# A change to a kernel

A Trainium2 kernel in Tile. Each change is traced through the code before it is run; then its result is given, and at the end why.

## The inputs

From the reference program:

~~~python
D_MODEL = 1024
BATCH = 1
SEQ = 512
DEPTH = 2
M_HEADS = 4
M_HEAD_DIM = 128
M_WIDTH = M_HEADS * M_HEAD_DIM
M_CONV = 4
M_CHUNK = 128
M_INIT = -1e30
ROPE_DIM = 64
ROPE_THETA = 10000.0
S_HEADS = 8
S_HEAD_DIM = ROPE_DIM
S_WIDTH = S_HEADS * S_HEAD_DIM
S_KV_RANK = 256
IDX_HEADS = 4
IDX_DIM = ROPE_DIM
IDX_TOPK_MAX = 256
S_QBLOCK = 64
DA_HEADS = 4
DA_HEAD_DIM = ROPE_DIM
DA_V_DIM = 2 * DA_HEAD_DIM
DA_WIDTH = DA_HEADS * DA_V_DIM
DA_QBLOCK = 128
N_BRANCH = 3
BRANCH_WIDTH = 512
FF_DIM = ((8 * D_MODEL + 3 * 256 - 1) // (3 * 256)) * 256
EPS = 1e-6
_SEG_SIZES = (
    2 * M_WIDTH,
    M_WIDTH,
    M_WIDTH,
    2 * M_HEADS,
    S_WIDTH,
    S_KV_RANK,
    IDX_HEADS * IDX_DIM,
    IDX_DIM,
    IDX_HEADS,
    2 * DA_HEADS * DA_HEAD_DIM,
    2 * DA_HEADS * DA_HEAD_DIM,
    DA_WIDTH,
    N_BRANCH * D_MODEL,
)
IN_COLS = sum(_SEG_SIZES)
EXPAND = 2
D_INNER = EXPAND * D_MODEL
NEG = -1e30
A_WIDTH = D_INNER // 2
POOL_SIZES = (2, 4, 8, 16)
B_GROUPS = 4
def setup_inputs(seed=0):
    out = dict(first_inputs(seed))
    for name, value in second_inputs(seed + 1).items():
        if name != "x":
            out[name + "_2"] = value
    return out
def setup_inputs(seed=0):
    import zlib
    import numpy as np
    out = dict(_drawn_inputs(seed))
    spreads = {}
    factors = {'b_gate': 6.873,
     'mlstm_conv_b': 3.14,
     'mlstm_norm_g': 5.177,
     'dsa_kv_norm_g': 8.0,
     'dsa_q_norm_g': 8.0,
     'dsa_k_norm_g': 8.0,
     'diff_q_norm_g': 4.37,
     'diff_k_norm_g': 4.245,
     'diff_lambda': 4.205,
     'diff_out_norm_g': 3.55,
     'even_norm_2': 7.877,
     'even_pool_scale_2': 8.0,
     'even_bs_2': 8.0,
     'odd_norm_2': 8.0}
    for name, (base, spread) in spreads.items():
        noise = np.random.default_rng([zlib.crc32(name.encode()), seed]).standard_normal(out[name].shape)
        drawn = base * np.exp(spread * noise) if base else spread * noise
        out[name] = __import__('jax').numpy.asarray(drawn.astype(out[name].dtype))
    for name, factor in factors.items():
        out[name] = (out[name] * factor).astype(out[name].dtype)
    return out
~~~

## The kernel

This version passes the check below. Parts that the changes do not touch are left out, as marked.

~~~python
import math
from contextlib import ExitStack
import concourse.bass as bass
import concourse.tile as tile
from concourse import mybir
from concourse._compat import with_exitstack
from concourse.masks import make_identity
FT = mybir.dt.float32
FR = mybir.dt.float32r
AF = mybir.ActivationFunctionType
OP = mybir.AluOpType
AX = mybir.AxisListType
P = 128
D = 1024
T = 512
NT = T // P
KD = D // P
# ... lines 18 to 21 left out
C_MQK, C_MV, C_MO, C_IF, C_SQ, C_CKV, C_IK, C_DQ, C_DK, C_DV, C_G = (
    0, 1024, 1536, 2048, 2056, 2568, 3080, 3148, 3660, 4172, 4684)
SLOTS = 8
NDIL = 3
DILS = (1, 4, 16)
POOLS = (2, 4, 8, 16)
class Net:
    def __init__(self, ctx, tc, ins, out, dumps=None):
        self.tc, self.nc, self.ins, self.out = tc, tc.nc, ins, out
        self.dumps = dumps or {}
        self.n = 0
        pool = lambda name, **kw: ctx.enter_context(tc.tile_pool(name=name, bufs=1, **kw))
        self.cp = pool("cp")
        self.wp = pool("wp")
        self.sp = pool("sp")
        self.tp = pool("tp")
        self.pp = pool("pp", space=bass.MemoryType.PSUM)
        self.dp = pool("dp", space=bass.MemoryType.DRAM)
    def tile(self, pool, shape, tag, bufs, dt=FT):
# ... lines 41 to 51 stand in the diff
        return self.tile(self.tp, (P, n), "small", 40)
    def ps(self, tag="g", shape=(P, T)):
        return self.tile(self.pp, shape, tag, {"g": 4, "s": 2, "t": 2}[tag])
    def dump(self, name, ap):
        if name in self.dumps:
# ... lines 57 to 63 stand in the diff
            lo = self.tile(self.wp, (P, a, b), "wlo", 4, FR)
            f = lambda t: t.rearrange("p a b -> p (a b)")
# ... lines 66 to 68 left out
    def units(self, w, r0, nk, c0, n):
        step = max(1, 1024 // n)
        out = []
        for k in range(0, nk, step):
            kn = min(step, nk - k)
            src = w[r0 + k * P:r0 + (k + kn) * P, c0:c0 + n].rearrange("(k p) n -> p k n", p=P)
            hi, lo = self.unit(src, kn, n)
            out += [(hi[:, j, :], lo[:, j, :]) for j in range(kn)]
        return out
    def gemm(self, x, w, n, evac, side, tail):
        nc = self.nc
        nk = len(w)
        no = NT if side == "A" else n // P
        wide = n if side == "A" else T
        ps = [self.ps("g") for _ in range(no)]
        def step(k, o):
            xh, xl = x[k]
            wh, wl = w[k]
            s = slice(o * P, (o + 1) * P)
            if side == "A":
                ops = ((xh[:, s], wh), (xh[:, s], wl), (xl[:, s], wh))
            else:
                ops = ((wh[:, s], xh), (wh[:, s], xl), (wl[:, s], xh))
            for j, (a, b) in enumerate(ops):
                nc.tensor.matmul(ps[o][:, :wide], a, b, start=(k == 0 and j == 0), stop=(k == nk - 1 and j == 2))
        for k in range(nk - tail):
            for o in range(no):
                step(k, o)
# ... lines 97 to 103 stand in the diff
    def rstd(self, ss, n, count):
        nc = self.nc
        ms = self.small(n)
        nc.vector.tensor_scalar(ms, ss, 1.0 / count, EPS, op0=OP.mult, op1=OP.add)
        r = self.small(n)
# ... lines 109 to 120 stand in the diff
    def transpose4(self, srcs):
        tr = self.ps("t")
        for j, s in enumerate(srcs):
            self.nc.tensor.transpose(tr[:, j * P:(j + 1) * P], s, self.ident)
        return tr
    def setup(self):
        nc, ins = self.nc, self.ins
        cp = self.cp
# ... lines 129 to 132 left out
        self.xd = [ins["x"][0, i * P:(i + 1) * P, :] for i in range(NT)]
# ... lines 134 to 140 stand in the diff
        self.xT = [(self.xh[:, k, :], self.xl[:, k, :]) for k in range(KD)]
        self.master = cp.tile([P, T], FT, name="master")
        nc.gpsimd.memset(self.master, 0.0)
        self.tri = self.master[:, 3 * P:]
        nc.gpsimd.affine_select(self.tri, self.tri, pattern=[[-1, P]], compare_op=OP.is_ge, fill=NEG,
                                base=0, channel_multiplier=1)
# ... lines 147 to 152 left out
        self.last = cp.tile([P, P], FT, name="last")
        nc.gpsimd.memset(self.last, 0.0)
        nc.gpsimd.affine_select(self.last, self.last, pattern=[[0, P]], compare_op=OP.not_equal, fill=1.0,
# ... lines 156 to 163 stand in the diff
        xn = [self.tmp(), self.tmp()]
        ss = self.small(2)
# ... lines 166 to 174 left out
    def norm(self, g1d):
        gb = self.s4((P, D))
        self.bcast_load(gb, g1d)
        for i in range(NT):
            xn = self.normed(i, gb)
            for hf in range(2):
                tr = self.transpose4([xn[hf][:, j * P:(j + 1) * P] for j in range(4)])
                tr3 = tr.rearrange("p (k t) -> p k t", t=P)
                ks, ts = slice(hf * 4, hf * 4 + 4), slice(i * P, (i + 1) * P)
                self.split(self.xh[:, ks, ts], self.xl[:, ks, ts], tr3)
    @staticmethod
    def swapped(ap3):
# ... lines 187 to 210 stand in the diff
        self.bcast_load(g, g1d)
        nc.vector.tensor_mul(c, self.rc, g[:, None, :].to_broadcast([P, NT, 64]))
        for a, b in ((0, 32), (32, 0)):
# ... lines 214 to 221 stand in the diff
    def scores(self, ps, w, q, k, ts):
        nc = self.nc
        nc.tensor.matmul(ps[:, :w], q[0][:, ts], k[0][:, :w], start=True, stop=False)
        nc.tensor.matmul(ps[:, :w], q[0][:, ts], k[1][:, :w], start=False, stop=False)
# ... lines 226 to 232 stand in the diff
        return s
    def probs_T(self, p, w, dst):
        nc = self.nc
        tr = self.ps("t")
        for j in range(w // P):
            nc.tensor.transpose(tr[:, j * P:(j + 1) * P], p[:, j * P:(j + 1) * P], self.ident)
# ... lines 239 to 245 stand in the diff
            for h in range(4):
                ps = self.ps("s")
# ... lines 248 to 254 stand in the diff
                else:
                    nc.vector.scalar_tensor_tensor(wk, r[:, :w], iw[:, i, h:h + 1], wk, op0=OP.mult, op1=OP.add)
# ... lines 257 to 302 stand in the diff
                pr = []
                for c in range(2):
                    hp = slice(c * 64, c * 64 + 64)
# ... lines 306 to 309 left out
                r = self.small(2)
                nc.vector.reciprocal(r, tot)
# ... lines 312 to 322 stand in the diff
                ss = self.small(1)
                nc.scalar.activation(sq, y[:, i, :], AF.Square, accum_out=ss)
# ... lines 325 to 328 left out
    def lam(self, lam2d, li):
# ... lines 330 to 337 left out
        nc.vector.reduce_sum(s, pr, axis=AX.X)
        nc.scalar.activation(s, s, AF.Exp)
        out = self.tile(self.tp, (P, 1), "lamn", 1)
# ... lines 341 to 347 stand in the diff
        nc.scalar.copy(z[:, 3:3 + T], ps)
        y = self.tmp()
        nc.vector.tensor_scalar(y, z[:, 0:T], cw[:, 0, j:j + 1], cb[:, j:j + 1], op0=OP.mult, op1=OP.add)
        for a in range(1, 4):
# ... lines 352 to 358 stand in the diff
        S = (P, NT, 4)
# ... lines 360 to 362 left out
        nc.scalar.activation(e, a, AF.Exp, scale=-1.0)
# ... lines 364 to 374 left out
        ps = self.ps("t")
        nc.tensor.matmul(ps[:, :16], self.upto, lf.rearrange("p a b -> p (a b)"), start=True, stop=True)
        b = self.tile(self.tp, S, "gb2", 2)
        c = self.tile(self.tp, S, "gb2", 2)
# ... lines 379 to 385 stand in the diff
        nc.vector.memset(mp, NEG)
        C = None
# ... lines 388 to 399 stand in the diff
            nc.vector.reduce_max(mm[:, 0:4], dm, axis=AX.X)
# ... lines 401 to 412 left out
            nc.vector.tensor_scalar(e[:, 12:16], mm[:, 4:8], -1.0, None, op0=OP.mult)
# ... lines 414 to 438 stand in the diff
                    nc.vector.tensor_add(den[:, h:h + 1], den[:, h:h + 1], it[:, P:P + 1])
                else:
# ... lines 441 to 449 stand in the diff
                    else:
                        nc.vector.scalar_tensor_tensor(newC[:, h, :], C[:, h, :], e[:, 4 + h:5 + h], cp[:, :P + 1],
                                                       op0=OP.mult, op1=OP.add)
                sq = self.tile(self.tp, (P, P), "sq", 2)
# ... lines 454 to 462 left out
            r = self.rstd(ss, 4, P)
# ... lines 464 to 470 stand in the diff
            for pr in range(2):
                hi, lo = yT.pairs[pr]
                self.split(hi[:, :, ts], lo[:, :, ts], tr3[:, pr * 2:pr * 2 + 2, :])
    def chunks(self, n):
        out = Chunks()
        for a in range(0, n, 2):
            w = min(2, n - a)
            hi, lo = self.s4((P, w, T), FR), self.s4((P, w, T), FR)
# ... lines 479 to 497 stand in the diff
        w = ins["w_in"][li]
        self.norm(ins["norm_mix_g"][li])
        cgs, sgs = self.lay((P, 4, NT, 64)), self.lay((P, 4, NT, 64))
        cs = {n: self.rope_gains(ins[f"{n}_norm_g"][li], cgs[:, j], sgs[:, j])
              for j, n in enumerate(("dsa_q", "dsa_k", "diff_q", "diff_k"))}
        gkv = self.tile(self.tp, (P, 256), "gkv", 1)
        self.bcast_load(gkv, ins["dsa_kv_norm_g"][li])
        gout = self.tile(self.tp, (P, P), "gout", 1)
        self.bcast_load(gout, ins["diff_out_norm_g"][li])
        lamn, keep = self.lam(ins["diff_lambda"][li], li)
        nc.vector.tensor_scalar(gout, gout, keep, None, op0=OP.mult)
        gm2 = self.tile(self.tp, (P, T), "gm2", 1)
        self.bcast_load(gm2, ins["mlstm_norm_g"][li].rearrange("h d -> (h d)"))
        nc.vector.tensor_scalar(gm2, gm2, 0.5, None, op0=OP.mult)
        ifb = self.tile(self.tp, (P, 8), "ifb", 1)
        self.bcast_load(ifb, ins["mlstm_gate_b"][li])
        bg = self.tile(self.tp, (P, 24), "bg", 1)
        self.columns(ins["b_gate"][li].rearrange("(j p) -> j p", p=P), 24, bg)
        nc.vector.tensor_scalar(bg, bg, 0.5, None, op0=OP.mult)
        cw = self.tile(self.tp, (P, 4, 8), "cw", 1)
        self.columns(ins["mlstm_conv_w"][li].rearrange("a (j p) -> (a j) p", p=P), 32, cw.rearrange("p a j -> p (a j)"))
        cb = self.tile(self.tp, (P, 8), "cb", 1)
        self.columns(ins["mlstm_conv_b"][li].rearrange("(j p) -> j p", p=P), 8, cb)
        ckvT = self.chunks(2)
        iqs = [self.s4((P, 2, T), FR) for _ in range(2)]
        ck_hi, ck_lo = ckvT.pairs[0]
        def evac(i, ps):
            ts = slice(i * P, (i + 1) * P)
            sq = self.tmp()
            ss = self.small(1)
            nc.scalar.activation(sq[:, :256], ps[:, :256], AF.Square, accum_out=ss)
            r = self.rstd(ss, 1, 256)
            nat = self.tmp((P, 4, P))
            nc.vector.scalar_tensor_tensor(nat[:, 0:2, :].rearrange("p a b -> p (a b)"), ps[:, :256], r, gkv,
                                           op0=OP.mult, op1=OP.mult)
            self.rope(nat[:, 2:4, :].rearrange("p a (b d) -> p (a b) d", d=64),
                      ps[:, 256:].rearrange("p (h d) -> p h d", d=64), self.rc[:, i, :], self.rs[:, i, :], 4)
            tr = self.transpose4([nat[:, j, :] for j in range(4)]).rearrange("p (a t) -> p a t", t=P)
            self.split(ck_hi[:, :, ts], ck_lo[:, :, ts], tr[:, 0:2, :])
            for pr in range(2):
                self.split(iqs[pr][:, 0, ts], iqs[pr][:, 1, ts], tr[:, 2 + pr, :])
        self.gemm(self.xT, self.units(w, 0, KD, C_CKV, T), T, evac, "A", KD)
        iks = self.s4((P, 2, T), FR)
        iw = self.tile(self.tp, (P, NT, 4), "iw", 1)
        gt = self.tile(self.tp, (P, NT, 8), "gt", 1)
        uw = self.tile(self.wp, (P, KD, 76), "wraw", 2)
        nc.sync.dma_start(uw[:, :, 0:68], w[:, C_IK:C_IK + 68].rearrange("(k p) n -> p k n", p=P))
        nc.sync.dma_start(uw[:, :, 68:76], w[:, C_IF:C_IF + 8].rearrange("(k p) n -> p k n", p=P))
        uh = self.tile(self.wp, (P, KD, 76), "whi", 4, FR)
        ul = self.tile(self.wp, (P, KD, 76), "wlo", 4, FR)
        self.split(uh, ul, uw)
        def evac(i, ps):
            ts = slice(i * P, (i + 1) * P)
            nat = self.tmp((P, 2, 64))
            self.rope(nat[:, 0:1, :], ps[:, None, 0:64], self.rc[:, i, :], self.rs[:, i, :], 1)
            nc.vector.tensor_copy(nat[:, 1, :], nat[:, 0, :])
            nc.vector.tensor_scalar(iw[:, i, :], ps[:, 64:68], 0.0625, None, op0=OP.mult)
            nc.vector.tensor_add(gt[:, i, :], ps[:, 68:76], ifb)
            tr = self.ps("t")
            nc.tensor.transpose(tr[:, :P], nat.rearrange("p a b -> p (a b)"), self.ident)
# ... lines 558 to 630 stand in the diff
                sg = [None] * gn
                def evac_g(o, ps):
                    th = self.tmp()
# ... lines 634 to 636 left out
                def evac_u(o, ps):
                    nc.vector.tensor_mul(sg[o], sg[o], ps)
                    self.split(*hT[g0 + o], sg[o])
# ... lines 640 to 646 stand in the diff
        out = self.chunks(KD) if last else None
        for g in range(2):
            th = [None] * 4
            def evac_g(o, ps):
                th[o] = self.tmp()
                j = br * KD + g * 4 + o
                nc.scalar.activation(th[o], ps, AF.Tanh, bias=bg[:, j:j + 1], scale=0.5)
            def evac_b(o, ps):
                j = g * 4 + o
                first = self.acc[j] is None
                if first:
                    if j % 2 == 0:
                        self.acct = self.s4()
                    self.acc[j] = self.acct[:, j % 2, :]
                t = self.acc[j] if first else th[o]
                nc.vector.scalar_tensor_tensor(t, th[o], 1.0, ps, op0=OP.add, op1=OP.mult)
                if not first:
                    nc.vector.tensor_add(self.acc[j], self.acc[j], t)
                if last:
                    self.split(*out[j], self.acc[j])
            self.gemm(self.xT, self.units(ins["w_in"][li], 0, KD, C_G + br * D + g * T, T), T, evac_g, "B", 4)
            self.gemm(y, self.units(ins["w_branch"][li, br], 0, 4, g * T, T), T, evac_b, "B", 4)
        return out
    def even(self):
        nc, ins = self.nc, self.ins
        w = ins["even_w_in_2"][0]
        self.norm(ins["even_norm_2"][0])
        A = D
        v = [self.s4((P, A)) for _ in range(NT)]
        for half in range(2):
            def evac(i, ps):
                nc.scalar.copy(v[i][:, half * T:(half + 1) * T], ps)
# ... lines 679 to 685 stand in the diff
        bsb = self.lay((P, 4, P))
        self.bcast_load(bsb.rearrange("p g t -> p (g t)"), ins["even_bs_2"][0].rearrange("g t -> (g t)"))
        psc = self.tile(self.tp, (P, 8), "cb", 1)
        self.columns(ins["even_pool_scale_2"][0].rearrange("(j p) -> j p", p=P), 8, psc)
        inv = self.tile(self.tp, (P, 4, 16), "cw", 1)
# ... lines 691 to 695 left out
        for g in range(2):
            um = [None] * 4
            def evac_u(o, ps):
# ... lines 699 to 705 left out
                nc.vector.tensor_add(um[o].rearrange("p (n t) -> p n t", t=P), mx.rearrange("p (n t) -> p n t", t=P),
# ... lines 707 to 719 stand in the diff
            sg = [None] * 4
            def evac_a(o, ps):
                grp = g * 2 + o // 2
                win = POOLS[grp]
                pad = 16
                a = self.tile(self.tp, (P, T + pad), "pad", 2)
                nc.vector.memset(a[:, :pad], 0.0)
# ... lines 727 to 733 stand in the diff
                    cur, st = nx, st * 2
# ... lines 735 to 756 left out
    def odd(self):
        nc, ins = self.nc, self.ins
        w = ins["odd_w_in_2"][0]
# ... lines 760 to 766 stand in the diff
        offs = (0, 256, 256 + T)
        for sl in range(SLOTS):
            bias = self.lay((P, 256 + 2 * T))
            for g in range(NDIL):
                slope = float(2.0 ** (-8.0 * (g * SLOTS + sl + 1) / (NDIL * SLOTS)))
                c = slice(offs[g], offs[g + 1] if g < 2 else None)
                nc.vector.tensor_scalar(bias[:, c], dist[:, c], -slope / scale, None, op0=OP.mult)
            qk = [[None] * 3, [None] * 3]
            for part in range(2):
                st = [self.s4((P, 2, T), FR) for _ in range(NDIL)]
                def evac(o, ps):
# ... lines 778 to 785 stand in the diff
            sg = self.tmp()
            def evac_gc(o, ps):
# ... lines 788 to 794 stand in the diff
                ss = []
                for g in range(NDIL):
                    j0 = max(0, i - 1) if g == 0 else 0
                    wd = (i + 1 - j0) * P
                    bs = bias[:, (256 - wd if g == 0 else offs[g] + T - wd):(256 if g == 0 else offs[g] + T)]
# ... lines 800 to 816 stand in the diff
                                         start=(g == 0 and j == 0), stop=(g == 2 and j == wd // P - 1))
                t1 = self.small(1)
                nc.vector.reduce_sum(t1, tot, axis=AX.X)
                nc.vector.reciprocal(t1, t1)
                nc.scalar.activation(yn[:, i, :], yp[:, :P], AF.Copy, scale=t1)
# ... lines 822 to 828 stand in the diff
                     cw[:, 0:3, :].rearrange("p a j -> p (a j)"))
        y = self.chunks(8)
        for g in range(2):
# ... lines 832 to 835 left out
            def evac_x(o, ps):
                z = self.tile(self.tp, (P, T + 16), "pad", 2)
# ... lines 838 to 842 left out
                for a in range(1, 3):
                    nc.vector.scalar_tensor_tensor(t, z[:, a:a + T], cw[:, a, j:j + 1], t, op0=OP.mult, op1=OP.add)
# ... lines 845 to 851 stand in the diff
                self.split(*y[g * 4 + o], t)
# ... lines 853 to 856 left out
    def slot_units(self, w, part, sl):
        out = []
        for k in range(0, KD, 2):
            c0 = part * NDIL * D + sl * P
# ... lines 861 to 867 stand in the diff
                hi = self.tile(self.wp, (P, 2, 3 * P), "whi", 4, FR)
# ... lines 869 to 883 left out
class Chunks(list):
# ... lines 885 to 896 stand in the diff
    net.setup()
    for li in range(2):
# ... lines 899 to 914 left out
    dist = [np.where((d0 >= 0) & (d0 <= 128), d0, far)]
# ... lines 916 to 927 left out
def kernel(**inputs):
# ... lines 929 to 934 left out
    arrays, ins = {}, {}
    for n, a in given.items():
        arrays[f"in_{n}_dram"] = a
        ins[n] = nc.dram_tensor(f"in_{n}_dram", a.shape, mybir.dt.from_np(a.dtype), kind="ExternalInput").ap()
# ... lines 939 to 943 left out
~~~

## The check

Each version is built for the chip and then run in the instruction-level simulator with its race detector on. The run must end, and the outputs must be finite and agree with the reference within bounds. A version can fail by a data race, a semaphore race, a deadlock, NaN or inf, wrong values, a read of memory that it has not written, or a refusal by the build. The simulator fills memory that was never written with NaN and refuses most reads of bytes that still belong to an earlier tile. Tile gives a tile its slot at its first write; tiles of one tag take their slots in the order in which the code first writes them, while other ready work may be reordered; a deadlock over slots is found when the kernel is built. The race detector takes semaphore waits and drains, with what follows from them, as order. Queue order serves between TensorE's matmuls and transposes, except in the row-tile case below; on another engine it does not order a compute instruction's write after an earlier compute instruction's read, whatever the distance. It also counts as data races, when nothing orders them, two engines on one PSUM bank and 32-partition quadrant, reads included; two matmuls from different row tiles of one tiling mode into one bank and quadrant; and two Pool instructions in which different Q7 cores both read or both write the same 16 partitions, the cores being counted from each operand's start partition. A wait on an engine's compute instruction covers its earlier compute instructions. Most reads of SBUF or PSUM bytes last written under another tensor's name are refused, padding included.

## Change 1, to the kernel above

~~~diff
--- before.py
+++ after.py
@@ -41,11 +41,17 @@
         self.n += 1
         return pool.tile(list(shape), dt, name=f"{tag}_{self.n}", tag=tag, bufs=bufs)
     def s4(self, shape=(P, 2, T), dt=FT):
-        return self.tile(self.sp, shape, "s4", 18, dt)
+        return self.tile(self.sp, shape, "s4", 12, dt)
     def tmp(self, shape=(P, T), dt=FT):
-        return self.tile(self.tp, shape, "tmp", 6, dt)
-    def att(self, shape=(P, T), dt=FT):
-        return self.tile(self.tp, shape, "att", 6, dt)
+        return self.tile(self.tp, shape, "tmp", 7, dt)
+    def att(self, tag, shape=(P, T)):
+        return self.tile(self.tp, shape, f"a{tag}", {"s": 6, "pt": 3, "y": 2}[tag])
+    def ld(self, src, shape=(P, NT, P)):
+        t = self.tile(self.tp, shape, "ld", 5)
+        self.nc.scalar.dma_start(t, src)
+        return t
+    def scratch(self):
+        return self.tile(self.dp, (NT, P, T), "scr", 10)
     def lay(self, shape):
         return self.tile(self.cp, shape, "lay", 2)
     def small(self, n):
@@ -57,7 +63,7 @@
             self.nc.sync.dma_start(self.dumps[name], ap)
     def unit(self, src, a, b):
         nc = self.nc
-        with self.tc.high_priority(offset=400):
+        with self.tc.high_priority(offset=200000):
             raw = self.tile(self.wp, (P, a, b), "wraw", 2)
             nc.sync.dma_start(raw, src)
             hi = self.tile(self.wp, (P, a, b), "whi", 4, FR)
@@ -97,7 +103,8 @@
         for o in range(no):
             for k in range(max(0, nk - tail), nk):
                 step(k, o)
-            evac(o, ps[o])
+            with self.tc.high_priority(offset=100000):
+                evac(o, ps[o])
     def split(self, hi, lo, src):
         self.nc.scalar.activation(hi, src, AF.Copy)
         self.nc.vector.tensor_sub(lo, src, hi.bitcast(FT))
@@ -109,12 +116,12 @@
         nc.gpsimd.tensor_tensor(r, ms, self.nhalf[:, :n], op=OP.pow)
         return r
     def bcast_load(self, dst, src1d):
-        self.nc.gpsimd.dma_start(dst, bass.AP(tensor=src1d.tensor, offset=src1d.offset,
+        self.nc.sync.dma_start(dst, bass.AP(tensor=src1d.tensor, offset=src1d.offset,
                                               ap=[[0, P]] + [list(q) for q in src1d.ap]))
     def columns(self, src2d, rows, dst):
         nc = self.nc
         t = self.tmp((P, P))
-        nc.gpsimd.dma_start(t[:rows, :], src2d)
+        nc.sync.dma_start(t[:rows, :], src2d)
         tr = self.ps("t")
         nc.tensor.transpose(tr[:, :rows], t[:rows, :], self.ident[:rows, :rows])
         nc.vector.tensor_copy(dst, tr[:, :rows])
@@ -134,7 +141,7 @@
         self.x = []
         for i in range(NT):
             t = self.s4((P, D))
-            nc.scalar.dma_start(t, self.xd[i])
+            nc.sync.dma_start(t, self.xd[i])
             self.x.append(t)
         self.xh = cp.tile([P, KD, T], FR, name="xh")
         self.xl = cp.tile([P, KD, T], FR, name="xl")
@@ -156,8 +163,8 @@
                                 base=-(P - 1), channel_multiplier=1)
         self.rc = cp.tile([P, NT, 64], FT, name="rc")
         self.rs = cp.tile([P, NT, 64], FT, name="rs")
-        nc.gpsimd.dma_start(self.rc, ins["rope_c"].rearrange("(i p) d -> p i d", p=P))
-        nc.gpsimd.dma_start(self.rs, ins["rope_s"].rearrange("(i p) d -> p i d", p=P))
+        nc.sync.dma_start(self.rc, ins["rope_c"].rearrange("(i p) d -> p i d", p=P))
+        nc.sync.dma_start(self.rs, ins["rope_s"].rearrange("(i p) d -> p i d", p=P))
     def normed(self, i, gb):
         nc = self.nc
         x = self.x[i]
@@ -187,24 +194,24 @@
         v = ap3.rearrange("p h (t d) -> p h t d", t=2)
         return bass.AP(tensor=v.tensor, offset=v.offset + 32,
                        ap=[list(q) for q in v.ap][:2] + [[-32, 2], [1, 32]])
-    def rope(self, out3, z3, c2, s2, h):
-        nc = self.nc
-        t1 = self.tmp((P, h, 64))
-        t2 = self.tmp((P, h, 64))
-        nc.vector.tensor_mul(t1, z3, c2[:, None, :].to_broadcast([P, h, 64]))
+    def rope(self, out3, z3, c2, s2, h, t2=None):
+        nc = self.nc
+        t2 = self.tmp((P, h, 64)) if t2 is None else t2
         s4 = s2.rearrange("p (o t d) -> p o t d", o=1, t=2).to_broadcast([P, h, 2, 32])
         nc.vector.tensor_mul(t2.rearrange("p h (t d) -> p h t d", t=2), self.swapped(z3), s4)
-        nc.vector.tensor_add(out3, t1, t2)
-    def head_norm_rope(self, ps, out3, c2, s2):
-        nc = self.nc
-        sq = self.tmp()
+        nc.vector.tensor_mul(out3, z3, c2[:, None, :].to_broadcast([P, h, 64]))
+        nc.vector.tensor_add(out3, out3, t2)
+    def head_norm_rope(self, ps, c2, s2):
+        nc = self.nc
+        h3 = lambda t: t.rearrange("p (h d) -> p h d", d=64)
+        sq, zn = self.tmp(), self.tmp()
         nc.scalar.activation(sq, ps, AF.Square)
         ss = self.small(8)
-        nc.vector.reduce_sum(ss, sq.rearrange("p (h d) -> p h d", d=64), axis=AX.X)
+        nc.vector.reduce_sum(ss, h3(sq), axis=AX.X)
         r = self.rstd(ss, 8, 64)
-        zn = self.tmp((P, 8, 64))
-        nc.vector.tensor_mul(zn, ps.rearrange("p (h d) -> p h d", d=64), r[:, :, None].to_broadcast([P, 8, 64]))
-        self.rope(out3, zn, c2, s2, 8)
+        nc.vector.tensor_mul(h3(zn), h3(ps), r[:, :, None].to_broadcast([P, 8, 64]))
+        self.rope(h3(zn), h3(zn), c2, s2, 8, h3(sq))
+        return zn
     def rope_gains(self, g1d, c, s):
         nc = self.nc
         g = self.tile(self.tp, (P, 64), "g64", 2)
@@ -214,8 +221,11 @@
             nc.vector.tensor_mul(s[:, :, a:a + 32], self.rs[:, :, a:a + 32],
                                  g[:, None, b:b + 32].to_broadcast([P, NT, 32]))
         return c, s
-    def pair_stack(self, nat, pair):
-        tr = self.transpose4([nat[i].rearrange("p h d -> p (h d)")[:, pair * P:(pair + 1) * P] for i in range(NT)])
+    def pair_load(self, scr, pair):
+        return self.ld(scr[:, :, pair * P:(pair + 1) * P].rearrange("i p c -> p i c"))
+    def pair_stack(self, scr, pair):
+        nat = self.pair_load(scr, pair)
+        tr = self.transpose4([nat[:, i, :] for i in range(NT)])
         st = self.s4(dt=FR)
         self.split(st[:, 0, :], st[:, 1, :], tr)
         return st
@@ -226,7 +236,7 @@
         nc.tensor.matmul(ps[:, :w], q[1][:, ts], k[0][:, :w], start=False, stop=True)
     def softmax(self, ps, w, bias, scale, total):
         nc = self.nc
-        s = self.att()
+        s = self.att("s")
         m = self.small(1)
         nc.vector.tensor_tensor_reduce(s[:, :w], ps[:, :w], bias, -scale, BIG, op0=OP.add, op1=OP.min, accum_out=m)
         nc.scalar.activation(s[:, :w], s[:, :w], AF.Exp, bias=m, scale=-1.0, accum_out=total)
@@ -239,7 +249,7 @@
         nc.scalar.copy(dst[:, :w], tr[:, :w])
     def indexer(self, iq, ik, iw):
         nc = self.nc
-        bias = [self.tri]
+        out = []
         for i in range(1, NT):
             w = (i + 1) * P
             wk = self.tile(self.tp, (P, w), "tk", 3)
@@ -248,7 +258,7 @@
                 pr, hp = h // 2, slice((h % 2) * 64, (h % 2) * 64 + 64)
                 self.scores(ps, w, [iq[pr][hp, a, :] for a in range(2)], [ik[hp, a, :] for a in range(2)],
                             slice(i * P, (i + 1) * P))
-                r = self.att()
+                r = self.att("s")
                 nc.scalar.activation(r[:, :w], ps[:, :w], AF.Relu)
                 if h == 0:
                     nc.vector.tensor_scalar(wk, r[:, :w], iw[:, i, 0:1], 0.0, op0=OP.mult, op1=OP.add)
@@ -257,46 +267,49 @@
             dg = wk[:, i * P:w]
             nc.gpsimd.affine_select(dg, dg, pattern=[[-1, P]], compare_op=OP.is_ge, fill=-BIG,
                                     base=0, channel_multiplier=1)
+            out.append(wk)
+        return out
+    def topk(self, score):
+        nc = self.nc
+        for wk in score:
             for _ in range(16):
                 m8 = self.small(8)
                 nc.vector.max(m8, wk)
                 nc.vector.match_replace(wk, m8, wk, -3.4e38)
             nc.vector.tensor_scalar(wk, wk, -3.35e38, NEG, op0=OP.is_gt, op1=OP.mult)
-            bias.append(wk)
-        return bias
+        return [self.tri] + score
     def dsa(self, q, k, v, bias, yT):
         nc = self.nc
         for pair in range(4):
             qs, ks = self.pair_stack(q, pair), self.pair_stack(k, pair)
-            y = self.att((P, NT, P))
+            vn = self.pair_load(v, pair)
+            y = self.att("y", (P, NT, P))
             for i in range(NT):
                 w = (i + 1) * P
-                tot = self.small(2)
-                yp = self.ps("s")
                 for c in range(2):
                     hp = slice(c * 64, c * 64 + 64)
                     ps = self.ps("s")
                     self.scores(ps, w, [qs[hp, a, :] for a in range(2)], [ks[hp, a, :] for a in range(2)],
                                 slice(i * P, (i + 1) * P))
-                    p = self.softmax(ps, w, bias[i], 0.125, tot[:, c:c + 1])
-                    pt = self.att()
+                    tot = self.small(1)
+                    p = self.softmax(ps, w, bias[i], 0.125, tot)
+                    pt = self.att("pt")
                     self.probs_T(p, w, pt)
-                    h = pair * 2 + c
+                    yp = self.ps("t")
                     for j in range(i + 1):
-                        nc.tensor.matmul(yp[:, c * 64:c * 64 + 64], pt[:, j * P:(j + 1) * P], v[j][:, h, :],
+                        nc.tensor.matmul(yp[:, :64], pt[:, j * P:(j + 1) * P], vn[:, j, hp],
                                          start=(j == 0), stop=(j == i))
-                r = self.small(2)
-                nc.vector.reciprocal(r, tot)
-                nc.vector.tensor_mul(y[:, i, :].rearrange("p (c d) -> p c d", d=64),
-                                     yp[:, :P].rearrange("p (c d) -> p c d", d=64),
-                                     r[:, :, None].to_broadcast([P, 2, 64]))
+                    r = self.small(1)
+                    nc.vector.reciprocal(r, tot)
+                    nc.scalar.activation(y[:, i, hp], yp[:, :64], AF.Copy, scale=r)
             tr = self.transpose4([y[:, i, :] for i in range(NT)])
             self.split(yT[pair][0], yT[pair][1], tr)
     def diff(self, q, k, v, lamn, gout, yT):
         nc = self.nc
         for h in range(4):
             qs, ks = self.pair_stack(q, h), self.pair_stack(k, h)
-            y = self.att((P, NT, P))
+            vn = self.pair_load(v, h)
+            y = self.att("y", (P, NT, P))
             for i in range(NT):
                 w = (i + 1) * P
                 tot = self.small(2)
@@ -312,11 +325,11 @@
                 kap = self.small(1)
                 nc.vector.tensor_scalar(kap, r[:, 1:2], tot[:, 0:1], lamn, op0=OP.mult, op1=OP.mult)
                 nc.vector.scalar_tensor_tensor(pr[0][:, :w], pr[1][:, :w], kap, pr[0][:, :w], op0=OP.mult, op1=OP.add)
-                pt = self.att()
+                pt = self.att("pt")
                 self.probs_T(pr[0], w, pt)
-                yp = self.ps("s")
+                yp = self.ps("t")
                 for j in range(i + 1):
-                    nc.tensor.matmul(yp[:, :P], pt[:, j * P:(j + 1) * P], v[j][:, h * P:(h + 1) * P],
+                    nc.tensor.matmul(yp[:, :P], pt[:, j * P:(j + 1) * P], vn[:, j, :],
                                      start=(j == 0), stop=(j == i))
                 nc.scalar.activation(y[:, i, :], yp[:, :P], AF.Copy, scale=r[:, 0:1])
                 sq = self.tile(self.tp, (P, P), "sq", 2)
@@ -341,7 +354,7 @@
         nc.vector.tensor_sub(out, s[:, 1:2], s[:, 0:1])
         nc.vector.tensor_scalar(out, out, -init, None, op0=OP.add)
         return out, 1.0 - init
-    def conv_silu(self, ps, cw, cb, j, dst):
+    def conv_silu(self, ps, cw, cb, j):
         nc = self.nc
         z = self.tile(self.tp, (P, T + 16), "pad", 2)
         nc.vector.memset(z[:, :3], 0.0)
@@ -352,7 +365,8 @@
             nc.vector.scalar_tensor_tensor(y, z[:, a:a + T], cw[:, a, j:j + 1], y, op0=OP.mult, op1=OP.add)
         th = self.tmp()
         nc.scalar.activation(th, y, AF.Tanh, scale=0.5)
-        nc.vector.scalar_tensor_tensor(dst, th, 1.0, y, op0=OP.add, op1=OP.mult)
+        nc.vector.scalar_tensor_tensor(th, th, 1.0, y, op0=OP.add, op1=OP.mult)
+        return th
     def gates_if(self, gt):
         nc = self.nc
         f = gt[:, :, 4:8]
@@ -379,7 +393,7 @@
         nc.vector.tensor_copy(b, ps[:, :16].rearrange("p (a b) -> p a b", b=4))
         nc.vector.tensor_sub(c, gt[:, :, 0:4], b)
         return c, b
-    def mlstm(self, q, k, kn, v, og, c, b, yT):
+    def mlstm(self, q, k, v, og, c, b, yT):
         nc = self.nc
         dh = P ** -0.5
         mp = self.small(4)
@@ -388,12 +402,19 @@
         for n in range(NT):
             ts = slice(n * P, (n + 1) * P)
             cn, bn = c[:, n, :], b[:, n, :]
-            dg = self.att((P, 4, P))
+            qn, kT = (self.ld(a[:, :, ts].rearrange("h p t -> p h t")) for a in (q, k))
+            vn = self.ld(v[n], (P, T))
+            on = self.ld(og[n], (P, T))
+            if n < NT - 1:
+                tr = self.transpose4([kT[:, h, :] for h in range(4)])
+                kn = self.att("s", (P, 4, P))
+                nc.scalar.copy(kn.rearrange("p h d -> p (h d)"), tr)
+            dg = self.att("pt", (P, 4, P))
             nc.vector.tensor_mul(dg, self.ident[:, None, :].to_broadcast([P, 4, P]),
                                  cn[:, :, None].to_broadcast([P, 4, P]))
             cb = self.ps("s")
             nc.tensor.matmul(cb, self.ones, dg.rearrange("p h s -> p (h s)"), start=True, stop=True)
-            dm = self.att((P, 4, P))
+            dm = self.att("s", (P, 4, P))
             nc.vector.tensor_add(dm, cb.rearrange("p (h s) -> p h s", s=P),
                                  self.tri[:, None, :].to_broadcast([P, 4, P]))
             mm = self.small(8)
@@ -414,25 +435,25 @@
             nc.scalar.activation(e, e, AF.Exp)
             den = self.small(4)
             ss = self.small(4)
-            y = self.att((P, 4, P))
+            y = self.att("y", (P, 4, P))
             for h in range(4):
                 nc.scalar.activation(dm[:, h, :], dm[:, h, :], AF.Exp, bias=nm[:, h:h + 1])
                 sp = self.ps("s")
-                nc.tensor.matmul(sp[:, :P], q[:, h, ts], k[:, h, ts], start=True, stop=True)
+                nc.tensor.matmul(sp[:, :P], qn[:, h, :], kT[:, h, :], start=True, stop=True)
                 nc.vector.scalar_tensor_tensor(dm[:, h, :], sp[:, :P], 0.25 * dh, dm[:, h, :], op0=OP.mult, op1=OP.mult,
                                                accum_out=den[:, h:h + 1])
             tr = self.transpose4([dm[:, h, :] for h in range(4)])
-            wt = self.att()
+            wt = self.att("pt")
             nc.scalar.copy(wt, tr)
             if n < NT - 1:
-                newC = self.tile(self.tp, (P, 4, P + 1), "tk", 3)
+                newC = self.tile(self.tp, (P, 4, P + 1), "mc", 2)
             for h in range(4):
                 hs = slice(h * P, (h + 1) * P)
                 num = self.ps("s")
-                nc.tensor.matmul(num[:, :P], wt[:, hs], v[n][:, hs], start=True, stop=True)
+                nc.tensor.matmul(num[:, :P], wt[:, hs], vn[:, hs], start=True, stop=True)
                 if n > 0:
                     qc = self.ps("s")
-                    nc.tensor.matmul(qc[:, :P + 1], q[:, h, ts], C[:, h, :], start=True, stop=True)
+                    nc.tensor.matmul(qc[:, :P + 1], qn[:, h, :], C[:, h, :], start=True, stop=True)
                     it = self.tile(self.tp, (P, P + 1), "inter", 2)
                     nc.scalar.activation(it, qc[:, :P + 1], AF.Copy, scale=e[:, 8 + h:9 + h])
                     nc.vector.tensor_add(y[:, h, :], num[:, :P], it[:, :P])
@@ -441,9 +462,9 @@
                     nc.vector.tensor_copy(y[:, h, :], num[:, :P])
                 if n < NT - 1:
                     kw = self.tile(self.tp, (P, P), "kw", 2)
-                    nc.vector.tensor_scalar(kw, kn[h][:, n, :], e[:, h:h + 1], 0.25 * dh, op0=OP.mult, op1=OP.mult)
+                    nc.vector.tensor_scalar(kw, kn[:, h, :], e[:, h:h + 1], 0.25 * dh, op0=OP.mult, op1=OP.mult)
                     cp = self.ps("t")
-                    nc.tensor.matmul(cp[:, :P], kw, v[n][:, hs], start=True, stop=True)
+                    nc.tensor.matmul(cp[:, :P], kw, vn[:, hs], start=True, stop=True)
                     nc.tensor.matmul(cp[:, P:P + 1], kw, self.ones[:, 0:1], start=True, stop=True)
                     if n == 0:
                         nc.vector.tensor_copy(newC[:, h, :], cp[:, :P + 1])
@@ -464,7 +485,7 @@
             f = self.small(4)
             nc.vector.tensor_mul(f, r, rd)
             for h in range(4):
-                nc.vector.scalar_tensor_tensor(y[:, h, :], y[:, h, :], f[:, h:h + 1], og[n][:, h * P:(h + 1) * P],
+                nc.vector.scalar_tensor_tensor(y[:, h, :], y[:, h, :], f[:, h:h + 1], on[:, h * P:(h + 1) * P],
                                                op0=OP.mult, op1=OP.mult)
             tr = self.transpose4([y[:, h, :] for h in range(4)])
             tr3 = tr.rearrange("p (h t) -> p h t", t=P)
@@ -479,19 +500,19 @@
             out.pairs.append((hi, lo))
             out += [(hi[:, j, :], lo[:, j, :]) for j in range(w)]
         return out
-    def project(self, src, w, r0, scale):
+    def project(self, src, w, r0, scale, keep=True):
         nc = self.nc
         n = len(src)
         old = self.xd
         self.xd = [self.tile(self.dp, (P, D), "xd", 8) for _ in range(NT)]
-        self.x = [self.s4((P, D)) for _ in range(NT)]
+        self.x = [self.s4((P, D)) for _ in range(NT)] if keep else None
         for half in range(2):
             c = slice(half * T, (half + 1) * T)
             def evac(i, ps):
-                t = self.x[i][:, c]
-                nc.scalar.dma_start(t, old[i][:, c])
+                t = self.x[i][:, c] if keep else self.tmp()
+                nc.sync.dma_start(t, old[i][:, c])
                 nc.vector.scalar_tensor_tensor(t, ps, scale, t, op0=OP.mult, op1=OP.add)
-                nc.scalar.dma_start(self.xd[i][:, c], t)
+                nc.sync.dma_start(self.xd[i][:, c], t)
             self.gemm(src, self.units(w, r0, n, half * T, T), T, evac, "A", 4)
     def layer(self, li):
         nc, ins = self.nc, self.ins
@@ -558,73 +579,68 @@
             self.split(iks[:, 0, ts], iks[:, 1, ts], tr[:, :P])
         self.gemm(self.xT, [(uh[:, k, :], ul[:, k, :]) for k in range(KD)], 76, evac, "A", KD)
         def heads(name):
-            nat = [self.s4((P, 2, 8, 64)) for _ in range(2)]
-            nat = [nat[i // 2][:, i % 2] for i in range(NT)]
+            scr = self.scratch()
             def evac(i, ps):
-                self.head_norm_rope(ps, nat[i], cs[name][0][:, i, :], cs[name][1][:, i, :])
-            return nat, evac
+                nc.sync.dma_start(scr[i], self.head_norm_rope(ps, cs[name][0][:, i, :], cs[name][1][:, i, :]))
+            return scr, evac
         def plain():
-            nat = [self.s4((P, 2, T)) for _ in range(2)]
-            nat = [nat[i // 2][:, i % 2] for i in range(NT)]
+            scr = self.scratch()
             def evac(i, ps):
-                nc.scalar.copy(nat[i], ps)
-            return nat, evac
-        q, ev = heads("dsa_q")
-        self.gemm(self.xT, self.units(w, 0, KD, C_SQ, T), T, ev, "A", 4)
-        bias = self.indexer(iqs, iks, iw)
+                nat = self.tmp()
+                nc.scalar.copy(nat, ps)
+                nc.sync.dma_start(scr[i], nat)
+            return scr, evac
+        def convs(part):
+            scr = self.scratch()
+            def evac(o, ps):
+                nc.sync.dma_start(scr[o], self.conv_silu(ps, cw, cb, part * 4 + o))
+            return scr, evac
+        def out_gate():
+            scr = self.scratch()
+            def evac(i, ps):
+                og = self.tmp()
+                nc.scalar.activation(og, ps, AF.Tanh, scale=0.5)
+                nc.vector.scalar_tensor_tensor(og, og, 1.0, gm2, op0=OP.add, op1=OP.mult)
+                nc.sync.dma_start(scr[i], og)
+            return scr, evac
+        def segment(col, made, side="A"):
+            scr, ev = made
+            self.gemm(self.xT, self.units(w, 0, KD, col, T), T, ev, side, 4)
+            return scr
         wkv = ins["dsa_w_kv_up"][li]
-        k, ev = heads("dsa_k")
+        score = self.indexer(iqs, iks, iw)
+        dq = segment(C_DQ, heads("diff_q"))
+        sk, ev = heads("dsa_k")
         self.gemm(ckvT, self.units(wkv, 0, 2, 0, T), T, ev, "A", 2)
-        v, ev = plain()
+        sv, ev = plain()
         self.gemm(ckvT, self.units(wkv, 0, 2, T, T), T, ev, "A", 2)
-        v = [t.rearrange("p (h d) -> p h d", d=64) for t in v]
-        self.acc = [None] * KD
-        yb = self.chunks(4)
-        self.dsa(q, k, v, bias, yb)
-        self.dump(f"yb{li}", yb.pairs[0][0].bitcast(FT))
-        q, ev = heads("diff_q")
-        self.gemm(self.xT, self.units(w, 0, KD, C_DQ, T), T, ev, "A", 4)
-        k, ev = heads("diff_k")
-        self.gemm(self.xT, self.units(w, 0, KD, C_DK, T), T, ev, "A", 4)
-        v, ev = plain()
-        self.gemm(self.xT, self.units(w, 0, KD, C_DV, T), T, ev, "A", 4)
-        self.branch(li, 1, yb, bg)
+        dk = segment(C_DK, heads("diff_k"))
+        dv = segment(C_DV, plain())
         yc = self.chunks(4)
-        self.diff(q, k, v, lamn, gout, yc)
+        self.diff(dq, dk, dv, lamn, gout, yc)
         self.dump(f"yc{li}", yc.pairs[0][0].bitcast(FT))
-        mq = [self.s4((P, 2, T)) for _ in range(2)]
-        mk = [self.s4((P, 2, T)) for _ in range(2)]
-        kn = [self.s4((P, 2, NT, P)) for _ in range(2)]
-        def evac_qk(part):
-            def evac(o, ps):
-                dst = (mq, mk)[part][o // 2][:, o % 2, :]
-                self.conv_silu(ps, cw, cb, part * 4 + o, dst)
-                if part:
-                    tr = self.transpose4([dst[:, n * P:(n + 1) * P] for n in range(NT)])
-                    nc.scalar.copy(kn[o // 2][:, o % 2].rearrange("p a b -> p (a b)"), tr)
-            return evac
-        self.gemm(self.xT, self.units(w, 0, KD, C_MQK, T), T, evac_qk(0), "B", 4)
-        self.gemm(self.xT, self.units(w, 0, KD, C_MQK + T, T), T, evac_qk(1), "B", 4)
-        v, ev = plain()
-        self.gemm(self.xT, self.units(w, 0, KD, C_MV, T), T, ev, "A", 4)
-        og = [self.s4((P, 2, T)) for _ in range(2)]
-        og = [og[i // 2][:, i % 2] for i in range(NT)]
-        def evac(i, ps):
-            nc.scalar.activation(og[i], ps, AF.Tanh, scale=0.5)
-            nc.vector.scalar_tensor_tensor(og[i], og[i], 1.0, gm2, op0=OP.add, op1=OP.mult)
-        self.gemm(self.xT, self.units(w, 0, KD, C_MO, T), T, evac, "A", 4)
-        self.branch(li, 2, yc, bg)
+        mq = segment(C_MQK, convs(0), "B")
+        mk = segment(C_MQK + T, convs(1), "B")
+        mv = segment(C_MV, plain())
+        og = segment(C_MO, out_gate())
         ya = self.chunks(4)
         c, b = self.gates_if(gt)
-        sel = lambda t, h: t[h // 2][:, h % 2, :]
-        self.mlstm(HeadSel(mq), HeadSel(mk), [kn[h // 2][:, h % 2] for h in range(4)], v, og, c, b, ya)
+        self.mlstm(mq, mk, mv, og, c, b, ya)
         self.dump(f"ya{li}", ya.pairs[0][0].bitcast(FT))
-        mT = self.branch(li, 0, ya, bg, last=True)
+        sq = segment(C_SQ, heads("dsa_q"))
+        self.acc = [None] * KD
+        bias = self.topk(score)
+        self.branch(li, 2, yc, bg)
+        yb = self.chunks(4)
+        self.dsa(sq, sk, sv, bias, yb)
+        self.dump(f"yb{li}", yb.pairs[0][0].bitcast(FT))
+        self.branch(li, 0, ya, bg)
+        mT = self.branch(li, 1, yb, bg, last=True)
         self.project(mT, ins["w_out"][li], 0, 0.5)
         self.dump(f"xm{li}", self.x[0])
         self.norm(ins["norm_ffn_g"][li])
         wg, wd = ins["w_gate_up"][li], ins["w_down"][li]
-        for f0, fn in ((0, 12), (12, 10)):
+        for f0, fn in ((0, 8), (8, 8), (16, 6)):
             hT = self.chunks(fn)
             for g0 in range(0, fn, 4):
                 gn = min(4, fn - g0)
@@ -640,7 +656,7 @@
                 col = (f0 + g0) * P
                 self.gemm(self.xT, self.units(wg, 0, KD, col, gn * P), gn * P, evac_g, "B", 8 if g0 == f0 == 0 else 4)
                 self.gemm(self.xT, self.units(wg, 0, KD, FF + col, gn * P), gn * P, evac_u, "B", 4)
-            self.project(hT, wd, f0 * P, 0.5)
+            self.project(hT, wd, f0 * P, 0.5, keep=f0 == 16)
         self.dump(f"x{li}", self.x[0])
     def branch(self, li, br, y, bg, last=False):
         nc, ins = self.nc, self.ins
@@ -679,7 +695,7 @@
             self.gemm(self.xT, self.units(w, 0, KD, 3 * A + half * T, T), T, evac, "A", KD if half == 0 else 4)
         wst = self.lay((P, 4, P))
         wsr = self.tmp((P, 4, P))
-        nc.gpsimd.dma_start(wsr, ins["even_ws_2"][0].rearrange("g t s -> t g s"))
+        nc.sync.dma_start(wsr, ins["even_ws_2"][0].rearrange("g t s -> t g s"))
         nc.gpsimd.affine_select(wsr, wsr, pattern=[[0, 4], [-1, P]], compare_op=OP.is_ge, fill=0.0,
                                 base=0, channel_multiplier=1)
         nc.scalar.copy(wst.rearrange("p g t -> p (g t)"), self.transpose4([wsr[:, g, :] for g in range(4)]))
@@ -707,13 +723,13 @@
                                      bsb[:, grp:grp + 1, :].to_broadcast([P, NT, P]))
                 nc.vector.tensor_mul(um[o], um[o], ps)
             def evac_g(o, ps):
-                t = self.att()
+                t = self.att("s")
                 silu2(t, ps)
                 nc.vector.tensor_mul(t, t, um[o])
                 self.split(*y[g * 4 + o], t)
             self.gemm(self.xT, self.units(w, 0, KD, 2 * A + g * T, T), T, evac_u, "B", 4)
             self.gemm(self.xT, self.units(w, 0, KD, 4 * A + g * T, T), T, evac_g, "B", 4)
-        self.project(y, ins["even_w_out_2"][0], D, 0.5)
+        self.project(y, ins["even_w_out_2"][0], D, 0.5, keep=False)
         y = self.chunks(8)
         for g in range(2):
             pooled = self.chunks(4)
@@ -727,7 +743,7 @@
                 nc.scalar.copy(a[:, pad:], ps)
                 cur, st = a, 1
                 while st < win:
-                    nx = self.att((P, T + pad))
+                    nx = self.tmp((P, T + pad))
                     if 2 * st < win:
                         nc.vector.memset(nx[:, :pad], 0.0)
                     nc.vector.tensor_add(nx[:, pad:], cur[:, pad:], cur[:, pad - st:pad - st + T])
@@ -760,7 +776,7 @@
         self.norm(ins["odd_norm_2"][0])
         scale = P ** -0.5
         dist = self.lay((P, 256 + 2 * T))
-        nc.gpsimd.dma_start(dist, ins["dist"])
+        nc.sync.dma_start(dist, ins["dist"])
         o1 = 3 * NDIL * D
         wo = ins["odd_w_out_2"][0]
         y = self.chunks(8)
@@ -778,8 +794,7 @@
                     self.split(st[o][:, 0, :], st[o][:, 1, :], ps)
                     qk[part][o] = st[o]
                 self.gemm(self.xT, self.slot_units(w, part, sl), 3 * P, evac, "B", 8 if sl == part == 0 else 4)
-            v = [self.s4((P, 2, 3, P)) for _ in range(2)]
-            v = [v[i // 2][:, i % 2] for i in range(NT)]
+            v = [self.tile(self.tp, (P, NDIL, P), "ld", 5) for _ in range(NT)]
             def evac_v(i, ps):
                 nc.scalar.copy(v[i].rearrange("p g d -> p (g d)"), ps[:, :3 * P])
             self.gemm(self.xT, self.slot_units(w, 2, sl), 3 * P, evac_v, "A", 4)
@@ -788,7 +803,7 @@
                 nc.scalar.activation(sg, ps, AF.Tanh, scale=0.5)
                 nc.vector.scalar_tensor_tensor(sg, sg, 1.0, ps, op0=OP.add, op1=OP.mult)
             self.gemm(self.xT, self.units(w, 0, KD, o1 + sl * P, P), P, evac_gc, "B", 4)
-            yn = self.att((P, NT, P))
+            yn = self.att("y", (P, NT, P))
             for i in range(NT):
                 ts = slice(i * P, (i + 1) * P)
                 mins = self.small(3)
@@ -800,17 +815,17 @@
                     ps = self.ps("s")
                     kk = [qk[1][g][:, a, j0 * P:] for a in range(2)]
                     self.scores(ps, wd, [qk[0][g][:, a, :] for a in range(2)], kk, ts)
-                    s = self.att()
+                    s = self.att("s")
                     nc.vector.tensor_tensor_reduce(s[:, :wd], ps[:, :wd], bs, -scale, BIG, op0=OP.add, op1=OP.min,
                                                    accum_out=mins[:, g:g + 1])
                     ss.append((s, wd, j0))
                 m = self.small(1)
                 nc.vector.tensor_reduce(m, mins, axis=AX.X, op=OP.min)
                 tot = self.small(3)
-                yp = self.ps("s")
+                yp = self.ps("t")
                 for g, (s, wd, j0) in enumerate(ss):
                     nc.scalar.activation(s[:, :wd], s[:, :wd], AF.Exp, bias=m, scale=-1.0, accum_out=tot[:, g:g + 1])
-                    pt = self.att()
+                    pt = self.att("pt")
                     self.probs_T(s, wd, pt)
                     for j in range(wd // P):
                         nc.tensor.matmul(yp[:, :P], pt[:, j * P:(j + 1) * P], v[j0 + j][:, g, :],
@@ -822,7 +837,7 @@
             tr = self.transpose4([yn[:, i, :] for i in range(NT)])
             nc.vector.tensor_mul(sg, sg, tr)
             self.split(*y[sl], sg)
-        self.project(y, wo, 0, 0.5)
+        self.project(y, wo, 0, 0.5, keep=False)
         o2 = o1 + D
         cw = self.tile(self.tp, (P, 4, 8), "cw", 1)
         self.columns(ins["odd_conv_w_2"][0].rearrange("a (j p) -> (a j) p", p=P), 24,
@@ -845,7 +860,7 @@
             def evac_b(o, ps):
                 nc.vector.tensor_mul(ct[o], ct[o], ps)
             def evac_g(o, ps):
-                t = self.att()
+                t = self.att("s")
                 nc.scalar.activation(t, ps, AF.Tanh, scale=0.5)
                 nc.vector.scalar_tensor_tensor(t, t, 1.0, ps, op0=OP.add, op1=OP.mult)
                 nc.vector.tensor_mul(t, t, ct[o])
@@ -861,7 +876,7 @@
             src = w[k * P:(k + 2) * P, part * NDIL * D:(part + 1) * NDIL * D]
             src = src.rearrange("(k p) (g c) -> p k g c", p=P, c=D)[:, :, :, sl * P:(sl + 1) * P]
             nc = self.nc
-            with self.tc.high_priority(offset=400):
+            with self.tc.high_priority(offset=200000):
                 raw = self.tile(self.wp, (P, 2, 3, P), "wraw", 2)
                 for kk in range(2):
                     nc.sync.dma_start(raw[:, kk], src[:, kk])
@@ -885,12 +900,6 @@
     def __init__(self):
         super().__init__()
         self.pairs = []
-class HeadSel:
-    def __init__(self, tiles):
-        self.tiles = tiles
-    def __getitem__(self, ix):
-        _, h, ts = ix
-        return self.tiles[h // 2][:, h % 2, ts]
 @with_exitstack
 def network(ctx: ExitStack, tc: tile.TileContext, ins, out, dumps=None):
     net = Net(ctx, tc, ins, out, dumps)
~~~

### Trace

1. The diff, hunk by hunk.
- Tags: `s4` 18→12, `tmp` 6→7, `att` split into `as` 6, `apt` 3, `ay` 2. New SBUF tag `ld` 5, new DRAM tag `scr` 10, new tag `mc` 2.
- Weight loads get priority offset 200000 and each gemm `evac` gets 100000.
- Several loads move from the gpsimd or scalar queue to sync.
- `rope`/`head_norm_rope` work in place in `zn`, with `sq` as scratch.
- `pair_stack` loads from DRAM scratch; `topk` is split from `indexer`.
- `dsa`, `diff` and odd move `yp` from PSUM tag `s` to `t`.
- `mlstm` reloads q, k, v, og per chunk and transposes k itself.
- `project` gains `keep`; with False the residual goes through `tmp`.
- `layer` is reordered: diff, mlstm, branch 2, dsa, branch 0, branch 1. The FFN is split 8, 8, 6.
- even: `nx` moves to `tmp`. odd: `v` moves to `ld`, and the first project uses `keep=False`.

2. `head_norm_rope`: does the in-place rope read overwritten data? `t2` is made from `self.swapped(z3)` before `tensor_mul(out3, z3, ...)` overwrites `zn`, and `sq` has been consumed by `reduce_sum` before `t2` reuses it. Tile tracks both hazards. In the other two calls `out3` is `nat` and `z3` is PSUM, so nothing aliases.

3. Scratch: each layer makes dq, sk, sv, dk, dv, mq, mk, mv, og, sq, which is 10. Every `scr[i]` is written for i = 0..3 before `ld` reads all four blocks. Convs write `[channel, t]` per head, and `"h p t -> p h t"` gives `qn[:, h, :]` as channel by time, what the score matmul needs. `ld` needs four tiles per mlstm chunk, three per attention pair and four per odd slot, all within 5.

4. PSUM tag `t`, two slots. In odd the first writes go tr(g=0), yp, tr(g=1), tr(g=2). tr(0) is copied out before yp's matmuls; yp holds one slot until g=2 ends. tr(1) takes the other, is copied to `pt`, and frees it for tr(2). With slots from a free pool this advances. In dsa and diff, `yp` follows the finished `probs_T`; two slots suffice.

5. DRAM tag `xd`: four old, four new per project. `self.x = None` after `keep=False` is followed by a `keep` project before the next norm; the FFN keeps at `f0 == 16`.

6. `s4`, 12 slots, in a layer. Start: ckvT 2, iqs 2, iks 1. diff: yc 4 plus qs and ks. Branch 2: yc 4 + ya 4 + acc 4 = 12. dsa: ya 4 + acc 4 = 8; pair 0 adds qs, ks, then yb pair 0. At pair 3, ya 4 + acc 4 + yb 4 = 12 are live and qs, ks need 2 more. Is that a deadlock? `branch(li, 0, ya, bg)` needs only acc already written, `tmp`, weight tags and PSUM `g`, none of which dsa uses. It can run ahead as ready work and free ya's four. No cycle is shown here.

7. Branch 1 with `last=True`: at j=6 acct 1 + yb 4 + out 6 = 11, and two are needed. The matmuls for o=3 do not depend on evac 2 (four `g` tiles), so yb is released and the lo tile gets a slot. Then `project(mT)`: mT 8 + x 4 = 12. The FFN's `hT` has 8 and the next `hT` waits for the previous project, which needs none of it.

8. even: v 4 + y 8 = 12 on the printed lines. The second part: pooled 4 + y 8 = 12, then y 8 + x 4 = 12. It fits.

9. odd: `y = self.chunks(8)` is four pairs of hi and lo, 8 `s4` tiles, first written by `self.split(*y[sl], sg)` at sl = 0, 2, 4, 6. Each slot also makes `st = [self.s4((P, 2, T), FR) for _ in range(NDIL)]` for two parts, 6 tiles. x is free after `norm`.
- sl=0: 6 for q and k; at the end y pair 0 comes, 2 held.
- sl=4: y pairs 0 and 1 are 4, plus 6 is 10.
- sl=6: 6 held plus 6 is 12; its q and k are done before the split writes pair 3, so 8 are held.
- sl=7: 8 held leave 4 free, and 6 are required, 14 in all.
Before the change y 8 + qk 6 + v 2 = 16 fitted 18.

10. Can anything release a slot at sl=7, as in step 6? The first writes take q0, q1, q2, k0; k1 finds none. q0 and k0 are read by `scores` for i = 0..3, but PSUM tag `s` is first written in code order: (i=0, g=1) precedes (i=1, g=0), and it needs k1. So q0 and k0 stay held after (0, 0).

11. Can `project(y, wo, 0, 0.5, keep=False)` release early y tiles? Every y tile is read in both halves. Half 0 may run k = 0..3, but its tail needs `y[7]`, which is written only at the end of sl=7. Half 1 needs all four PSUM `g` tiles, which half 0 holds until its evac. So no y tile is released.

12. Could the evac priority let sl=7's q and k go before y pair 3? Tiles of one tag are first written in code order, and `self.split(*y[6], sg)` stands before the sl=7 gemms. Priority does not change that order.

13. Space: `s4` gives back 24576 bytes per partition; `ld` adds 10240, `a*` about 9856, `tmp` about 2496 and `mc` about 4128. Net growth is near 2 KiB, and the total cannot be formed from the printed lines.

14. Weighing. Scratch, in-place rope, PSUM `t` and the layer's tight `s4` counts close. The odd layer's slot 7 needs 14 `s4` tiles from 12, with every holder waiting on work behind the missing tile, on any schedule respecting tag order. This cycle would be found at build time, ahead of any numeric check. The forecast is a deadlock; an out-of-space refusal is a remote alternative.

Verdict before the run: it deadlocks (chance of passing: 6 in 100).

### Result

The version deadlocked.

~~~text
DeadlockException: Deadlock detected!
Tile pad_5363_24726 (needed by I-24727, InstMemset from kernel.py::853) is waiting for a slot of tag 'pad' of pool 'tp' (bufs=2); all of that tag's slots are held by pad_5361_24690, pad_5362_24708.
Tile s4_5158_23672 (needed by I-23767, InstActivation from kernel.py::109) is waiting for a slot of tag 's4' of pool 'sp' (bufs=12); all of that tag's slots are held by s4_4206_19228, s4_4207_19229, s4_4208_19230, s4_4209_19231, s4_4210_19232, s4_4211_19233, s4_4212_19234, s4_4213_19235, s4_5139_23559, s4_5140_23560, s4_5141_23561, s4_5157_23671.
Tile g_5288_24202 (needed by I-24210, InstMatmult from kernel.py::99) is waiting for a slot of tag 'g' of pool 'pp' (bufs=4); all of that tag's slots are held by g_5173_23703, g_5174_23704, g_5286_24200, g_5287_24201.
Tile whi_5295_24318 (needed by I-24320, InstActivation from kernel.py::72) is waiting for a slot of tag 'whi' of pool 'wp' (bufs=4); all of that tag's slots are held by whi_5275_24178, whi_5278_24184, whi_5281_24190, whi_5284_24196.
Tile wraw_5300_24328 (needed by I-24329, InstDMACopy from kernel.py::68) is waiting for a slot of tag 'wraw' of pool 'wp' (bufs=2); all of that tag's slots are held by wraw_5294_24316, wraw_5297_24322.
Tile tmp_5312_24436 (needed by I-24437, InstDMACopy from kernel.py::513) is waiting for a slot of tag 'tmp' of pool 'tp' (bufs=7); all of that tag's slots are held by tmp_5195_23919, tmp_5290_24264, tmp_5291_24280, tmp_5292_24296, tmp_5293_24312, tmp_5310_24404, tmp_5311_24420.
If the tiles on a line above must be live at the same time, raise bufs= for their tag or give some of them another tag.
  line 949, in kernel: with tile.TileContext(nc) as tc:
~~~

## Trying a fix

Step 9 found it: s4_4206 to s4_4213 are the eight y tiles, s4_5139 to s4_5141 slot 7's q, s4_5157 its k0, and s4_5158 the k1 refused by bufs=12. Two tiles' worth can leave s4; tags tk and mc serve without new space.

~~~diff
--- before.py
+++ after.py
@@ -790,7 +790,10 @@
             qk = [[None] * 3, [None] * 3]
             for part in range(2):
-                st = [self.s4((P, 2, T), FR) for _ in range(NDIL)]
+                tag, bufs = (("mc", 2), ("tk", 3))[part]
+                st = [self.s4((P, 2, T), FR) for _ in range(NDIL - 1)]
+                st = [(t[:, 0, :], t[:, 1, :]) for t in st]
+                st.append([self.tile(self.tp, (P, T), tag, bufs, FR) for _ in range(2)])
                 def evac(o, ps):
-                    self.split(st[o][:, 0, :], st[o][:, 1, :], ps)
+                    self.split(st[o][0], st[o][1], ps)
                     qk[part][o] = st[o]
                 self.gemm(self.xT, self.slot_units(w, part, sl), 3 * P, evac, "B", 8 if sl == part == 0 else 4)
@@ -814,6 +817,6 @@
                     bs = bias[:, (256 - wd if g == 0 else offs[g] + T - wd):(256 if g == 0 else offs[g] + T)]
                     ps = self.ps("s")
-                    kk = [qk[1][g][:, a, j0 * P:] for a in range(2)]
-                    self.scores(ps, wd, [qk[0][g][:, a, :] for a in range(2)], kk, ts)
+                    kk = [qk[1][g][a][:, j0 * P:] for a in range(2)]
+                    self.scores(ps, wd, qk[0][g], kk, ts)
                     s = self.att("s")
                     nc.vector.tensor_tensor_reduce(s[:, :wd], ps[:, :wd], bs, -scale, BIG, op0=OP.add, op1=OP.min,
~~~

At slot 7, y's 8 and four q and k tiles make exactly 12. The third q pair fills mc's two slots, the third k pair two of tk's three; both tags serve only the layers in the printed lines. A (P, T) tile enlarges neither slot, so space stays. Left-out lines, or a later fault that the deadlock hid, are the remaining risk; a pass is more likely than not. Chance of passing: 73 in 100.

The patched version passed the check.

The run confirms that slot 7 fits once the third q and k pairs leave `s4`, and that no second fault stood behind it; the patched version was not run on a chip. It cures the deadlock for the check and keeps the cut to 12. It gives up slack: a slot's third q pair fills `mc`, so the next slot's must wait. Raising `s4` to 14 would give slot 7 its 14 tiles too, for 8192 bytes per partition; it was not run, and the printed lines do not show whether that space is there.

## Why change 1 failed

Tile gives slots in the order of first writes, so the build deadlocks when a first write finds every slot held by tiles whose remaining uses wait on that write. Here the holders are the eight tiles of `self.chunks(8)` and four of `st`, and the last trip needs two more. The only reader that could free the eight, `self.project(y, wo, 0, 0.5, keep=False)`, needs that trip's result. Before the change, 18 slots covered the 16 then needed.

On a chip. The build stops while the instructions are being ordered, so no program exists and nothing reaches a chip.

The trace in hindsight. The forecast was right. Steps 9 and 10 decided it, and the message bears both out.

Step 11 is false in the clause "Half 1 needs all four PSUM `g` tiles, which half 0 holds until its evac". Half 0 holds two, g_5286 and g_5287, and waits for g_5288; by allocation order g_5173 and g_5174 are the PSUM tiles of the stuck k1 and k2 of sl = 7. So "Half 0 may run k = 0..3" is false as well for its third and fourth outputs, which have no PSUM tile. Half 1 still gets none.

Step 5 on `self.x` and the `y` of step 8 lean on left-out lines. Since the patched version passes with `layer` unchanged, the doubts of steps 6 and 7 close in that run.

To carry over. When a tag's `bufs` is cut, add up, for each stretch of code that uses it, the tiles that are live at once at its fullest point, those that outlive a loop included. Where they exceed the cut, check whether any holder can be freed by work that does not need the tile left without a slot.
